# A change to a kernel

A Trainium2 kernel in Tile for eight cores. Each change is traced through the code before it is run; then its result is given, and at the end why.

## The inputs

From the reference program:

~~~python
D_MODEL = 1024
BATCH = 1
SEQ = 1024
DEPTH = 1
HEAD_DIM = 64
H_GROUP = D_MODEL // 128
W_GROUP = H_GROUP * HEAD_DIM
N_GROUPS = 3
D_MIX = N_GROUPS * W_GROUP
D_IN = N_GROUPS * 4 * W_GROUP + H_GROUP
CHUNK = 64
N_LEFT_CHUNKS = 8
BAND = (N_LEFT_CHUNKS + 1) * CHUNK
REL_CLIP = 128
Q_BLOCK = 128
EPS = 1e-6
kernel_name = "hymba_style_sb_chunk_fox_hybrid"
_drawn_inputs = setup_float32
def setup_float32(seed: int = 0) -> dict:
    key = jax.random.key(0)
    ks = jax.random.split(key, 10)
    f32 = jnp.float32
    x = jax.random.normal(ks[0], (BATCH, SEQ, D_MODEL), f32)
    norm_g = 1.0 + 0.02 * jax.random.normal(ks[1], (DEPTH, D_MODEL), f32)
    w_in = jax.random.normal(ks[2], (DEPTH, D_MODEL, D_IN), f32) * D_MODEL ** -0.5
    b_forget = 3.0 + 0.5 * jax.random.normal(ks[3], (DEPTH, H_GROUP), f32)
    q_norm_ch = 1.0 + 0.02 * jax.random.normal(ks[4], (DEPTH, HEAD_DIM), f32)
    k_norm_ch = 1.0 + 0.02 * jax.random.normal(ks[5], (DEPTH, HEAD_DIM), f32)
    q_norm_fox = 1.0 + 0.02 * jax.random.normal(ks[6], (DEPTH, HEAD_DIM), f32)
    k_norm_fox = 1.0 + 0.02 * jax.random.normal(ks[7], (DEPTH, HEAD_DIM), f32)
    rel_bias = 0.5 * jax.random.normal(ks[8], (DEPTH, H_GROUP, 2 * REL_CLIP + 1), f32)
    w_out = jax.random.normal(ks[9], (DEPTH, D_MIX, D_MODEL), f32) * D_MIX ** -0.5
    return {"x": x, "norm_g": norm_g, "w_in": w_in, "b_forget": b_forget,
            "q_norm_ch": q_norm_ch, "k_norm_ch": k_norm_ch,
            "q_norm_fox": q_norm_fox, "k_norm_fox": k_norm_fox,
            "rel_bias": rel_bias, "w_out": w_out}
def setup_float32(seed=0):
    import zlib
    import numpy as np
    out = dict(_drawn_inputs(seed))
    spreads = {}
    factors = {'norm_g': 6.671,
     'q_norm_ch': 8.0,
     'k_norm_ch': 8.0,
     'q_norm_fox': 8.0,
     'k_norm_fox': 8.0,
     'rel_bias': 3.834}
    for name, (base, spread) in spreads.items():
        noise = np.random.default_rng([zlib.crc32(name.encode()), seed]).standard_normal(out[name].shape)
        drawn = base * np.exp(spread * noise) if base else spread * noise
        out[name] = __import__('jax').numpy.asarray(drawn.astype(out[name].dtype))
    for name, factor in factors.items():
        out[name] = (out[name] * factor).astype(out[name].dtype)
    return out
def setup_inputs():
    return {k: jnp.asarray(v).astype(jnp.bfloat16) for k, v in setup_float32(0).items()}
~~~

## The kernel

This version passes the check below.

~~~python
import concourse.bass as bass
import concourse.tile as tile
from concourse import mybir
from concourse import replica_groups as rgs
BF = mybir.dt.bfloat16
FH = mybir.dt.float16
F32 = mybir.dt.float32
ALU = mybir.AluOpType
ACT = mybir.ActivationFunctionType
AX = mybir.AxisListType
NEG = -1.0e30
def input_shard_spec():
    return {}
def kernel(tc, ins, outs):
    nc = tc.nc
    x, w_in, w_out = ins["x"], ins["w_in"], ins["w_out"]
    out = outs[0]
    pid = nc.partition_id()
    S, D, NB = 1024, 1024, 8
    import contextlib
    with contextlib.ExitStack() as ctx:
        ctx.enter_context(nc.allow_non_contiguous_dma(reason="small strided parameter loads"))
        const = ctx.enter_context(tc.tile_pool(name="const", bufs=1))
        work = ctx.enter_context(tc.tile_pool(name="work", bufs=2))
        ps = ctx.enter_context(tc.tile_pool(name="ps", bufs=6, space=bass.MemoryType.PSUM))
        dram = ctx.enter_context(tc.tile_pool(name="dram", bufs=1, space=bass.MemoryType.DRAM))
        ET = mybir.EngineType
        MAN = {ET.Activation, ET.DVE, ET.PE, ET.Pool}
        ctx.enter_context(tc.manual_schedule(engines=MAN))
        def pst():
            return ps.tile([128, 512], F32, name="ps")
        def ptt(dt):
            return ps.tile([128, 1024], dt, name="pt", tag="pt", bufs=2)
        xall = const.tile([128, NB, D], BF, name="xall")
        xn = [xall[:, b, :] for b in range(NB)]
        wq = const.tile([128, 8, 129], BF, name="wq")
        wn = const.tile([128, 8, 256], BF, name="wn")
        wv = const.tile([128, 8, 384], BF, name="wv")
        def load_x(b, eng):
            eng.dma_start(out=xn[b], in_=x[0, b * 128:(b + 1) * 128, :])
        def load_w(dst, sec, n):
            col = pid * n + sec * 512
            nc.sync.dma_start(out=dst, in_=w_in[0, :, bass.ds(col, n)].rearrange("(k p) c -> p k c", p=128))
        gcol_b = const.tile([128, 8], BF, name="gcol_b")
        rb = const.tile([1, 257], BF, name="rb")
        load_x(0, nc.scalar)
        nc.scalar.dma_start(out=gcol_b[:], in_=ins["norm_g"][0, :].rearrange("(k p) -> p k", p=128))
        load_x(1, nc.scalar)
        load_x(2, nc.scalar)
        load_w(wq[:, :, 0:64], 0, 64)
        load_w(wq[:, :, 64:128], 1, 64)
        load_w(wq[:, :, 128:129], 12, 1)
        bfg_b = const.tile([128, 1], BF, name="bfg_b")
        nc.sync.dma_start(out=bfg_b[:], in_=ins["b_forget"][0:1, bass.ds(pid, 1)].to_broadcast([128, 1]))
        for b in range(3, 8):
            load_x(b, nc.sync)
        nc.sync.dma_start(out=rb[:], in_=ins["rel_bias"][0, bass.ds(pid, 1), :])
        for j, sec in enumerate((4, 5, 8, 9)):
            load_w(wn[:, :, 64 * j:64 * j + 64], sec, 64)
        gn_b = const.tile([128, 3], BF, name="gn_b")
        colv = lambda a: ins[a][0, :].rearrange("(p o) -> p o", o=1)
        nc.sync.dma_start(out=gn_b[0:64, 0:1], in_=colv("q_norm_ch"))
        nc.sync.dma_start(out=gn_b[64:128, 0:1], in_=colv("k_norm_ch"))
        nc.sync.dma_start(out=gn_b[0:64, 1:2], in_=colv("q_norm_fox"))
        nc.sync.dma_start(out=gn_b[0:64, 2:3], in_=colv("k_norm_fox"))
        for g in range(3):
            load_w(wv[:, :, 64 * g:64 * g + 64], 4 * g + 2, 64)
        for g in range(3):
            load_w(wv[:, :, 192 + 64 * g:192 + 64 * g + 64], 4 * g + 3, 64)
        def tri(name, dt, val_on, val_off, op, base, cm, step):
            t = const.tile([128, 128], dt, name=name)
            nc.gpsimd.memset(t[:], val_on)
            nc.gpsimd.affine_select(out=t[:], in_=t[:], pattern=[[step, 128]], compare_op=op,
                                    fill=val_off, base=base, channel_multiplier=cm)
            return t
        idb = tri("idb", BF, 1.0, 0.0, ALU.is_equal, 0, 1, -1)
        mhalf = const.tile([128, 4], F32, name="mhalf")
        nc.gpsimd.memset(mhalf[:], -0.5)
        warm = const.tile([128, 512], BF, name="warm")
        nc.vector.memset(warm[:], 0.0)
        idh = const.tile([128, 128], FH, name="idh")
        nc.vector.tensor_copy(idh[:], idb[:])
        gcol = const.tile([128, 8], F32, name="gcol")
        for _ in range(7):
            p = pst()
            nc.tensor.matmul(p[:], warm[:, 0:128], warm[:], start=True, stop=True)
        hT = const.tile([128, 8, S], BF, name="hT")
        ss = const.tile([128, 8], F32, name="ss")
        rr = const.tile([128, 8], F32, name="rr")
        rh = const.tile([128, 8], F32, name="rh")
        e64 = const.tile([128, 8], F32, name="e64")
        ms = const.tile([128, 8], F32, name="ms")
        def stats(b):
            sq = work.tile([128, D], BF, name="sqx")
            c = slice(b, b + 1)
            nc.scalar.activation(sq[:], xn[b], ACT.Square, accum_out=ss[:, c])
        def stats1(b):
            c = slice(b, b + 1)
            nc.gpsimd.tensor_scalar(ms[:, c], ss[:, c], 1.0 / D, 1e-6, op0=ALU.mult, op1=ALU.add)
            nc.gpsimd.tensor_tensor(rr[:, c], ms[:, c], mhalf[:, 0:1], op=ALU.pow)
        def stats2():
            nc.gpsimd.tensor_scalar(e64[:], ms[:], 64e-6, None, op0=ALU.mult)
            nc.gpsimd.tensor_scalar(rh[:], rr[:], 0.5, None, op0=ALU.mult)
        def xT(b):
            p = ptt(BF)
            for k in range(8):
                nc.tensor.transpose(p[:, k * 128:(k + 1) * 128], xn[b][:, k * 128:(k + 1) * 128], idb[:])
            nc.vector.tensor_copy(hT[:, :, b * 128:(b + 1) * 128], p[:].rearrange("p (k t) -> p k t", k=8))
        wqs = const.tile([128, 8, 129], FH, name="wqs")
        wns = const.tile([128, 8, 256], FH, name="wns")
        wvs = const.tile([128, 8, 384], FH, name="wvs")
        def scale_w(dst, src, ks=range(8), eng=None):
            for k in ks:
                if eng is None:
                    nc.vector.tensor_scalar(dst[:, k, :], src[:, k, :], gcol[:, k:k + 1], None, op0=ALU.mult)
                else:
                    eng.activation(dst[:, k, :], src[:, k, :], ACT.Copy, scale=gcol[:, k:k + 1])
        qk = {n: const.tile([66, S], FH, name=n) for n in ("qS", "kS", "qC", "kC", "qF", "kF")}
        qS, kS, qC, kC, qF, kF = (qk[n] for n in ("qS", "kS", "qC", "kC", "qF", "kF"))
        nS = const.tile([128, 8, 130], FH, name="nS")
        fl = const.tile([128, 8], F32, name="fl")
        bfg = const.tile([128, 1], F32, name="bfg")
        vv = const.tile([128, 8, 3, 64], BF, name="vv")
        sg = const.tile([128, 8, 192], F32, name="sg")
        def proj_sb(b):
            p = pst()
            for k in range(8):
                nc.tensor.matmul(p[:, 0:129], hT[:, k, b * 128:(b + 1) * 128], wqs[:, k, :],
                                 start=(k == 0), stop=(k == 7))
            nc.vector.tensor_scalar(nS[:, b, 0:129], p[:, 0:129], rr[:, b:b + 1], None, op0=ALU.mult)
        def sb_T(b):
            pt = pst()
            pv_ = pt[:].bitcast(FH) if hasattr(pt[:], "bitcast") else pt[:]
            for j in range(2):
                nc.tensor.transpose(pv_[:, j * 128:(j + 1) * 128], nS[:, b + j, 0:128], idh[:])
            cs = slice(b * 128, (b + 2) * 128)
            nc.vector.tensor_scalar(qS[0:64, cs], pv_[0:64, 0:256], -0.125, None, op0=ALU.mult)
            nc.scalar.activation(kS[0:64, cs], pv_[64:128, 0:256], ACT.Copy)
        pre = const.tile([128, 8], F32, name="fpre")
        zero8 = const.tile([128, 8], F32, name="zero8")
        def fox_scan():
            nc.scalar.activation(fl[:], nS[:, :, 128], ACT.Softplus, scale=-1.0, bias=bfg[:])
            nc.vector.memset(pre[:, 0:1], 0.0)
            nc.vector.tensor_tensor_scan(pre[:, 1:8], fl[:, 0:7], zero8[:, 0:7], 0.0, op0=ALU.add, op1=ALU.add)
        def fox_cum():
            p = pst()
            nc.tensor.matmul(p[:, 0:8], ucum[:], fl[:], start=True, stop=False)
            nc.tensor.matmul(p[:, 0:8], onesf[:], pre[:], start=False, stop=True)
            nc.vector.tensor_copy(nn[:, :, 256], p[:, 0:8])
            nc.vector.tensor_tensor(nn[:, :, 257], p[:, 0:8], nn[:, :, 256], op=ALU.subtract)
        st = {}
        nn = const.tile([128, 8, 258], FH, name="nn")
        def proj_norm(b):
            p = pst()
            for k in range(8):
                nc.tensor.matmul(p[:, 0:256], hT[:, k, b * 128:(b + 1) * 128], wns[:, k, :],
                                 start=(k == 0), stop=(k == 7))
            sq = work.tile([128, 256], F32, name="sqh")
            nc.scalar.activation(sq[:], p[:, 0:256], ACT.Square)
            st["q", b] = (p, sq)
        def norm_red(b):
            p, sq = st["q", b]
            r = work.tile([128, 8], F32, name="rsh", bufs=4)
            nc.vector.tensor_reduce(r[:, 0:4], sq[:].rearrange("p (g c) -> p g c", g=4), axis=AX.X, op=ALU.add)
            nc.gpsimd.tensor_scalar(r[:, 4:8], r[:, 0:4], e64[:, b:b + 1], None, op0=ALU.add)
            nc.gpsimd.tensor_tensor(r[:, 4:8], r[:, 4:8], mhalf[:], op=ALU.pow)
            st["n", b] = (p, r)
        def norm_mul(b):
            p, r = st["n", b]
            n = nn[:, b, :]
            nc.vector.tensor_tensor(n[:, 0:256].rearrange("p (g c) -> p g c", g=4),
                                    p[:, 0:256].rearrange("p (g c) -> p g c", g=4),
                                    r[:, 4:8].unsqueeze(2).to_broadcast([128, 4, 64]), op=ALU.mult)
        pN = {}
        def norm_T(b):
            n = nn[:, b, :]
            j = b % 2
            if j == 0:
                pN[b // 2] = (ptt(FH), ptt(FH))
            pc, pf = pN[b // 2]
            nc.tensor.transpose(pc[:, j * 128:(j + 1) * 128], n[:, 0:128], idh[:])
            nc.tensor.transpose(pf[0:64, j * 128:(j + 1) * 128], n[:, 128:192], idh[:])
            nc.tensor.transpose(pf[0:66, 256 + j * 128:256 + (j + 1) * 128], n[:, 192:258], idh[:])
        def norm_ev(b):
            pc, pf = pN[b // 2]
            cs = slice((b - 1) * 128, (b + 1) * 128)
            nc.scalar.activation(qC[0:64, cs], pc[0:64, 0:256], ACT.Copy, scale=gn[0:64, 0:1])
            nc.scalar.activation(kC[0:64, cs], pc[64:128, 0:256], ACT.Copy, scale=gn[64:128, 0:1])
            nc.vector.tensor_scalar(qF[0:64, cs], pf[0:64, 0:256], gn[0:64, 1:2], None, op0=ALU.mult)
            nc.vector.tensor_scalar(kF[:, cs], pf[0:66, 256:512], gn[0:66, 2:3], None, op0=ALU.mult)
        def proj_v(b):
            p = pst()
            for k in range(8):
                nc.tensor.matmul(p[:, 0:384], hT[:, k, b * 128:(b + 1) * 128], wvs[:, k, :],
                                 start=(k == 0), stop=(k == 7))
            nc.vector.tensor_scalar(vv[:, b, :, :].rearrange("p g c -> p (g c)"), p[:, 0:192], rr[:, b:b + 1], None,
                                    op0=ALU.mult)
            gr = work.tile([128, 192], F32, name="gr", bufs=3)
            nc.scalar.activation(gr[:], p[:, 192:384], ACT.Copy, scale=rh[:, b:b + 1])
            st["g", b] = gr
        def gate(b):
            gr = st["g", b]
            th = work.tile([128, 192], F32, name="th")
            nc.scalar.activation(th[:], gr[:], ACT.Tanh)
            nc.vector.scalar_tensor_tensor(sg[:, b, :], th[:], 1.0, gr[:], op0=ALU.add, op1=ALU.mult)
        def c0_of(hf, kb):
            return max(0, kb * 128 - hf * 512)
        nkb = lambda hf: 4 * hf + 4
        lp, wsb = {}, {}
        for hf in range(2):
            lp[hf] = const.tile([128, nkb(hf), 512], FH, name=f"lp{hf}")
            wsb[hf] = const.tile([128, nkb(hf), 512], BF, name=f"wsb{hf}")
        def sb_soft(hf, kb):
            c0 = c0_of(hf, kb)
            p = pst()
            q0 = hf * 512
            nc.tensor.matmul(p[:, c0:512], kS[:, kb * 128:(kb + 1) * 128], qS[:, q0 + c0:q0 + 512],
                             start=True, stop=True)
            nc.scalar.activation(lp[hf][:, kb, c0:512], p[:, c0:512], ACT.Softplus, scale=-1.0)
            if kb >= 4 * hf:
                d = lp[hf][:, kb, c0:c0 + 128]
                nc.gpsimd.affine_select(out=d, in_=d, pattern=[[1, 128]], compare_op=ALU.is_gt,
                                        fill=0.0, base=0, channel_multiplier=-1)
        sufs = {hf: const.tile([128, nkb(hf), 512], FH, name=f"suf{hf}") for hf in range(2)}
        def sb_suf(hf, kb):
            if kb == 0:
                return
            ns = sufs[hf]
            c0 = c0_of(hf, kb)
            if kb == nkb(hf) - 1:
                nc.vector.tensor_copy(ns[:, kb, c0:512], lp[hf][:, kb, c0:512])
            else:
                cp = c0_of(hf, kb + 1)
                nc.vector.tensor_tensor(ns[:, kb, cp:512], ns[:, kb + 1, cp:512], lp[hf][:, kb, cp:512], op=ALU.add)
                if cp > c0:
                    nc.vector.tensor_copy(ns[:, kb, c0:cp], lp[hf][:, kb, c0:cp])
        def sb_w(hf, kb):
            last = kb == nkb(hf) - 1
            c0 = c0_of(hf, kb)
            p = pst()
            q0 = hf * 512
            nc.tensor.matmul(p[:, c0:512], kS[:, kb * 128:(kb + 1) * 128], qS[:, q0 + c0:q0 + 512],
                             start=True, stop=False)
            if kb >= 4 * hf:
                nc.tensor.matmul(p[:, c0:c0 + 128], idb[:], mkq[:], start=False, stop=False)
            nc.tensor.matmul(p[:, c0:512], uinc[:], lp[hf][:, kb, c0:512], start=False, stop=last)
            if not last:
                cp = c0_of(hf, kb + 1)
                nc.tensor.matmul(p[:, cp:512], onesb[:], sufs[hf][:, kb + 1, cp:512], start=False, stop=True)
            nc.scalar.activation(wsb[hf][:, kb, c0:512], p[:, c0:512], ACT.Exp, scale=-1.0)
        def chunks_of(i, fox):
            if fox:
                return [list(range(c, min(c + 4, i + 1))) for c in range(0, i + 1, 4)]
            lo = max(0, i - 4)
            if i - lo == 4:
                return [[lo], list(range(lo + 1, i + 1))]
            return [list(range(lo, i + 1))]
        def att_z(i, fox):
            kt, qt = (kF, qF) if fox else (kC, qC)
            ch = chunks_of(i, fox)
            m = work.tile([128, 4], F32, name="mx", bufs=6)
            tiles = []
            for ci, bl in enumerate(ch):
                n = len(bl) * 128
                p = pst()
                adds = []
                for j, kb in enumerate(bl):
                    d = i - kb
                    cs = slice(j * 128, (j + 1) * 128)
                    if fox:
                        if d == 0:
                            adds.append((cs, idb[:], mc_qk[:]))
                    elif d == 1:
                        adds.append((slice(j * 128, (j + 2) * 128), idh[:], bb[:]))
                    elif d == 0 and j == 0:
                        adds.append((cs, idh[:], bb[:, 128:256]))
                    elif d == 4:
                        adds.append((cs, idb[:], mh4[:]))
                nc.tensor.matmul(p[:, 0:n], qt[:, i * 128:(i + 1) * 128], kt[:, bl[0] * 128:bl[0] * 128 + n],
                                 start=True, stop=not adds)
                for ai, (cs, l, r) in enumerate(adds):
                    nc.tensor.matmul(p[:, cs], l, r, start=False, stop=ai == len(adds) - 1)
                nc.vector.tensor_reduce(m[:, ci:ci + 1], p[:, 0:n], axis=AX.X, op=ALU.max, negate=True)
                tiles.append((p, n))
            if len(ch) == 2:
                nc.vector.tensor_tensor(m[:, 0:1], m[:, 0:1], m[:, 1:2], op=ALU.min)
            st[i, fox] = (m, tiles)
        den = const.tile([128, 8, 2], F32, name="den")
        def att_e(i, fox):
            m, tiles = st[i, fox]
            pr = work.tile([128, 1024], BF, name="pr", bufs=3)
            d = den[:, i, (1 if fox else 0):(2 if fox else 1)]
            o = 0
            for ci, (p, n) in enumerate(tiles):
                acc = d if ci == 0 else m[:, 2:3]
                nc.scalar.activation(pr[:, o:o + n], p[:, 0:n], ACT.Exp, bias=m[:, 0:1], accum_out=acc)
                o += n
            st["e", i, fox] = (pr, o, m, len(tiles))
        def att_t(i, fox):
            pr, o, m, nt = st["e", i, fox]
            d = den[:, i, (1 if fox else 0):(2 if fox else 1)]
            pt = ptt(BF)
            for j in range(o // 128):
                nc.tensor.transpose(pt[:, j * 128:(j + 1) * 128], pr[:, j * 128:(j + 1) * 128], idb[:])
            if nt == 2:
                nc.vector.tensor_tensor(d, d, m[:, 2:3], op=ALU.add)
            nc.vector.reciprocal(d, d)
            pT = work.tile([128, 1024], BF, name="pT", bufs=4)
            if fox:
                nc.vector.tensor_copy(pT[:, 0:o], pt[:, 0:o])
            else:
                nc.scalar.activation(pT[:, 0:o], pt[:, 0:o], ACT.Copy)
            st[i, fox] = pT
        PIECES = [[4, 5], [6, 7], [2, 3], [0, 1]]
        piece_of = {i: (pi, pc.index(i)) for pi, pc in enumerate(PIECES) for i in pc}
        mixed = [const.tile([128, len(pc), 192], BF, name=f"mixed{pi}") for pi, pc in enumerate(PIECES)]
        def pv(i):
            hf = i // 4
            late = i < 3
            if not late:
                for g in range(2):
                    gg = sg[:, i, 64 + 64 * g:128 + 64 * g]
                    nc.gpsimd.tensor_scalar(gg, gg, den[:, i, g:g + 1], None, op0=ALU.mult)
            cs = slice((i - 4 * hf) * 128, (i + 1 - 4 * hf) * 128)
            p = pst()
            for kb in range(i + 1):
                nc.tensor.matmul(p[:, 0:64], wsb[hf][:, kb, cs], vv[:, kb, 0, :], start=(kb == 0), stop=(kb == i))
            for fox in (False, True):
                pT = st[i, fox]
                lo = 0 if fox else max(0, i - 4)
                oc = slice(128, 192) if fox else slice(64, 128)
                for kb in range(lo, i + 1):
                    nc.tensor.matmul(p[:, oc], pT[:, (kb - lo) * 128:(kb - lo + 1) * 128],
                                     vv[:, kb, 2 if fox else 1, :], start=(kb == lo), stop=(kb == i))
            pi, j = piece_of[i]
            if late:
                nc.vector.tensor_tensor(mixed[pi][:, j, 0:64], p[:, 0:64], sg[:, i, 0:64], op=ALU.mult)
                for g in range(2):
                    c = slice(64 + 64 * g, 128 + 64 * g)
                    nc.vector.scalar_tensor_tensor(mixed[pi][:, j, c], p[:, c], den[:, i, g:g + 1], sg[:, i, c],
                                                   op0=ALU.mult, op1=ALU.mult)
            else:
                nc.vector.tensor_tensor(mixed[pi][:, j, :], p[:, 0:192], sg[:, i, :], op=ALU.mult)
        wo = const.tile([128, 12, D], BF, name="wo")
        ng = [8 // len(pc) for pc in PIECES]
        xr = [const.tile([128, 1024 // g], BF, name=f"xr{pi}") for pi, g in enumerate(ng)]
        recv = [const.tile([16 * len(pc), 8, 192], BF, name=f"recv{pi}") for pi, pc in enumerate(PIECES)]
        oall = [xall[:, pc[0]:pc[0] + len(pc), :].rearrange("p a n -> p (a n)").rearrange("p (r f) -> p r f", r=8)
                for pc in PIECES]
        RG = [list(range(8))]
        def late_loads():
            for g in range(3):
                for b2 in range(2):
                    i0 = 3 * b2 + g
                    t0, h = i0 // 2, i0 % 2
                    src = w_out[0, g * 512:(g + 1) * 512, :].rearrange("(a b c) n -> b c a n", b=2, c=64)
                    nc.sync.dma_start(out=wo[h * 64:h * 64 + 64, t0:t0 + 10:3, :], in_=src[b2])
            for pi, pc in enumerate(PIECES):
                w = 1024 // ng[pi]
                n = 16 * len(pc)
                for g in range(ng[pi]):
                    xs = x[0, pc[0] * 128:(pc[-1] + 1) * 128, g * w:(g + 1) * w].rearrange("(m r) f -> r m f", r=8)
                    nc.sync.dma_start(out=xr[pi][g * n:(g + 1) * n, :],
                                      in_=xs[bass.ds(pid, 1)].rearrange("o m f -> (o m) f"))
        cc_ = []
        def open_exchanges():
            cc_.append(ctx.enter_context(tc.collective(
                replica_groups=RG, shared_outs=[r[:] for r in recv] + [xall[:]], sems=2 * len(PIECES))))
        def exchange(pi):
            cc = cc_[0]
            s0 = cc.sems[pi]
            inc = cc.remote_dma_broadcast_einops(recv[pi][:], mixed[pi][:], remote_sem=s0,
                                                 rearrange="R (p S) b f -> S (b p) R f", sizes={"S": 8})
            cc.wait_inc(s0, inc, acquire=[recv[pi][:]])
        mTs = {}
        def out_T(pi):
            M = 16 * len(PIECES[pi])
            rv = recv[pi][:].rearrange("p r f -> p (r f)")
            mTs[pi] = []
            for h in range(2):
                p = ptt(BF)
                mT = const.tile([128, 6, M], BF, name=f"mT{pi}{h}")
                for t in range(6):
                    c = (6 * h + t) * 128
                    nc.tensor.transpose(p[:, t * M:(t + 1) * M], rv[:, c:c + 128], idb[0:M, 0:M])
                if h == 0:
                    nc.vector.tensor_copy(mT[:].rearrange("p t m -> p (t m)"), p[:, 0:6 * M])
                else:
                    nc.scalar.activation(mT[:].rearrange("p t m -> p (t m)"), p[:, 0:6 * M], ACT.Copy)
                mTs[pi].append(mT)
        def out_proj(pi):
            M = 16 * len(PIECES[pi])
            G, W = ng[pi], 1024 // ng[pi]
            ob = const.tile([128, W], BF, name=f"ob{pi}")
            pp = pst()
            for t in range(12):
                for n in range(G):
                    nc.tensor.matmul(pp[M * n:M * n + M, 0:W], mTs[pi][t // 6][:, t % 6, :], wo[:, t, n * W:(n + 1) * W],
                                     start=(t == 0), stop=(t == 11), tile_position=(0, M * n))
            nc.vector.tensor_tensor(ob[:], pp[:, 0:W], xr[pi][:], op=ALU.add)
            return ob
        def gather(pi, ob):
            cc = cc_[0]
            s1 = cc.sems[len(PIECES) + pi]
            for arm in tc.SwitchCoreId([ET.Pool], n=128):
                rank = arm.logical % 8
                base = arm.logical - rank
                phys = [rgs.logical_to_physical_core_id(base + r, arm.node_id_4) for r in range(8)]
                to = rgs.PhysicalAddress.from_phys(phys[0], node_id=arm.node_id_4)
                masks = [rgs.get_dma_mask_from_physical(p, phys[0]) for p in phys]
                cc.remote_dma(oall[pi][:, rank, :], ob[:], remote_sem=s1, pid=to.pnc, routing_id=to.rid,
                              dma_engine_mask=masks[rank])
                if rank == 0:
                    cc.wait_inc(s1, sum(bin(m).count("1") for m in masks), acquire=[oall[pi]])
            pc = PIECES[pi]
            W = 1024 // ng[pi]
            n = 16 * len(pc)
            for g in range(ng[pi]):
                eng = nc.sync if g % 2 == 0 or pi < len(PIECES) - 1 else nc.scalar
                eng.dma_start(out=out[0, pc[0] * 128:(pc[-1] + 1) * 128, g * W:(g + 1) * W]
                              .rearrange("(m r) f -> m r f", r=8),
                              in_=oall[pi][g * n:(g + 1) * n, :, :])
        def ctri(t, val_on, val_off, op, base, cm, step):
            nc.gpsimd.memset(t[:], val_on)
            nc.gpsimd.affine_select(out=t[:], in_=t[:], pattern=[[step, 128]], compare_op=op,
                                    fill=val_off, base=base, channel_multiplier=cm)
        uinc = const.tile([128, 128], FH, name="uinc")
        ucum = const.tile([128, 128], F32, name="ucum")
        onesf = const.tile([128, 128], F32, name="onesf")
        onesb = const.tile([128, 128], FH, name="onesb")
        flip = const.tile([128, 128], FH, name="flip")
        mkq = const.tile([128, 128], BF, name="mkq")
        mc_qk = const.tile([128, 128], BF, name="mc_qk")
        mh4 = const.tile([128, 128], BF, name="mh4")
        gn = const.tile([128, 3], F32, name="gn")
        rbc = const.tile([1, 1], F32, name="rbc")
        ext = const.tile([1, 512], FH, name="ext")
        extd = dram.tile([1, 512], FH, name="extd")
        tt = const.tile([128, 256], FH, name="tt")
        bb = const.tile([128, 256], FH, name="bb")
        nc.vector.memset(ext[:], 0.0)
        for n in ("qS", "kS", "qC", "kC"):
            nc.vector.memset(qk[n][64:66, :], 0.0)
        build = [
            lambda: ctri(uinc, 1.0, 0.0, ALU.is_ge, 0, 1, -1),
            lambda: ctri(ucum, 1.0 / 64, 0.0, ALU.is_ge, 0, -1, 1),
            lambda: (nc.gpsimd.memset(onesf[:], 1.0 / 64), nc.gpsimd.memset(onesb[:], 1.0)),
            lambda: nc.gpsimd.memset(qF[64:66, :], 64.0),
            lambda: nc.gpsimd.memset(gn[64:66, 1:3], 1.0),
            lambda: ctri(flip, 1.0, 0.0, ALU.is_equal, -127, 1, 1),
            lambda: ctri(mkq, 0.0, -NEG, ALU.is_gt, 0, -1, 1),
            lambda: ctri(mc_qk, 0.0, NEG, ALU.is_ge, 0, 1, -1),
            lambda: (nc.gpsimd.memset(mh4[:], 0.0), nc.gpsimd.memset(mh4[64:128, 0:64], NEG)),
        ]
        def load_bias():
            nc.vector.tensor_copy(rbc[:], rb[:, 256:257])
            nc.vector.tensor_scalar(ext[:, 0:257], rb[:], rbc[:], None, op0=ALU.subtract)
            nc.sync.dma_start(out=extd[:], in_=ext[:])
            e0 = extd[0:1, 1:2]
            nc.sync.dma_start(out=tt[:], in_=bass.AP(tensor=e0.tensor, offset=e0.offset, ap=[[1, 128], [1, 256]]))
        def build_bb():
            p = pst()
            nc.tensor.matmul(p[:, 0:128], tt[:, 128:256], flip[:], start=True, stop=True)
            nc.tensor.matmul(p[:, 128:256], tt[:, 0:128], flip[:], start=True, stop=True)
            nc.vector.tensor_copy(bb[:], p[:, 0:256])
            nc.vector.memset(bb[0:64, 192:256], -60000.0)
        def gains():
            nc.vector.tensor_copy(gn[0:64, 0:2], gn_b[0:64, 0:2])
            nc.vector.tensor_scalar(gn[64:128, 0:1], gn_b[64:128, 0:1], 8.0, None, op0=ALU.mult)
            nc.vector.tensor_scalar(gn[0:64, 2:3], gn_b[0:64, 2:3], 8.0, None, op0=ALU.mult)
        soft0 = [(0, kb) for kb in range(3, -1, -1)]
        soft1 = [(1, kb) for kb in range(7, -1, -1)]
        scr = const.tile([1, 2], F32, name="scr")
        for b in range(4):
            stats(b)
        for b in range(8):
            xT(b)
            stats1(b)
            build[b]()
            if b == 7:
                build[8]()
            if b + 4 < 8:
                stats(b + 4)
            if b == 2:
                nc.vector.tensor_copy(gcol[:], gcol_b[:])
                scale_w(wqs, wq)
                nc.vector.tensor_scalar(bfg[:], bfg_b[:], -1.0, None, op0=ALU.mult)
                for _ in range(6):
                    p = pst()
                    nc.tensor.matmul(p[:], warm[:, 0:128], warm[:], start=True, stop=True)
            if b == 3:
                nc.scalar.activation(scr[:, 0:1], bfg[0:1, :], ACT.Softplus)
            if b >= 3:
                proj_sb(b - 3)
            if b in (5, 7):
                sb_T(b - 5)
        stats2()
        proj_sb(5)
        proj_sb(6)
        proj_sb(7)
        scale_w(wns, wn, range(5))
        scale_w(wns, wn, range(5, 8), nc.scalar)
        sb_soft(*soft0[0])
        sb_soft(*soft0[1])
        sb_T(4)
        proj_norm(0)
        sb_T(6)
        norm_red(0)
        load_bias()
        late_loads()
        nc.vector.memset(zero8[:], 0.0)
        gains()
        fox_scan()
        proj_norm(1)
        sb_soft(*soft0[2])
        sb_soft(*soft0[3])
        fox_cum()
        pend = []
        todo = list(soft1)
        for u in range(2, 9):
            if u >= 3:
                norm_mul(u - 3)
            norm_red(u - 1)
            for h in pend:
                sb_suf(*h)
            if u == 6:
                build_bb()
            if u >= 5:
                scale_w(wvs, wv, range(2 * u - 10, 2 * u - 8))
            if u < 8:
                proj_norm(u)
            if u >= 3:
                norm_T(u - 3)
                if u % 2 == 0:
                    norm_ev(u - 3)
            now = [todo.pop(0) for _ in range(0 if u == 8 else 2 if u in (5, 7) else 1)]
            for h in now:
                sb_soft(*h)
            pend = now
            if u == 8:
                nc.scalar.activation(scr[:, 1:2], scr[:, 0:1], ACT.Exp)
        norm_mul(6)
        norm_mul(7)
        def NT():
            norm_T(6)
            norm_T(7)
            norm_ev(7)
        units = [(i, fox) for i in (4, 5, 6, 7, 3, 2, 1, 0) for fox in (False, True)]
        V = lambda b: (lambda: proj_v(b))
        W = lambda hf, kb: (lambda: sb_w(hf, kb))
        G = lambda b: (lambda: gate(b))
        P = lambda i: (lambda: pv(i))
        X = lambda pi: (lambda: exchange(pi))
        def OM(pi):
            return lambda: gather(pi, out_proj(pi))
        OT = lambda pi: (lambda: out_T(pi))
        U = lambda: [sb_suf(*h) for h in soft0]
        fill = {
            0: [NT, W(1, 7), W(1, 6), W(1, 5), W(1, 4)],
            1: [W(1, 3), W(1, 2), V(1)],
            2: [G(0), G(1), W(1, 1), W(1, 0), V(2), V(4)],
            3: [G(2), G(4), V(3)],
            4: [G(3), P(4), V(5), U],
            5: [G(5), V(6)],
            6: [P(5), X(0), G(6), V(7)],
            7: [P(6), G(7), W(0, 3), W(0, 2)],
            8: [W(0, 1), W(0, 0), OT(0)],
            9: [P(7), X(1), OM(0)],
            10: [],
            11: [P(3)],
            12: [],
            13: [P(2), X(2), OT(1)],
            14: [OM(1)],
            15: [P(1)],
        }
        open_exchanges()
        proj_v(0)
        att_z(*units[0])
        for u, un in enumerate(units):
            att_e(*un)
            if u == 0:
                for f in fill[u]:
                    f()
            if u + 1 < len(units):
                att_z(*units[u + 1])
            if u > 0:
                for f in fill[u]:
                    f()
            att_t(*un)
        pv(0)
        exchange(3)
        out_T(2)
        OM(2)()
        out_T(3)
        OM(3)()
~~~

## The check

Each version is built for the chip and then run in the instruction-level simulator with its race detector on. The run must end, and the outputs must be finite and agree with the reference within bounds. A version can fail by a data race, a semaphore race, a deadlock, NaN or inf, wrong values, a read of memory that it has not written, or a refusal by the build. The simulator fills memory that was never written with NaN and refuses most reads of bytes that still belong to an earlier tile. Tile gives a tile its slot at its first write; tiles of one tag take their slots in the order in which the code first writes them, while other ready work may be reordered; a deadlock over slots is found when the kernel is built.

## Change 1, to the kernel above

~~~diff
--- before.py
+++ after.py
@@ -388,17 +388,22 @@
                 else:
                     nc.scalar.activation(mT[:].rearrange("p t m -> p (t m)"), p[:, 0:6 * M], ACT.Copy)
                 mTs[pi].append(mT)
-        def out_proj(pi):
+        pps = {}
+        def out_proj(pi, t0, t1):
             M = 16 * len(PIECES[pi])
             G, W = ng[pi], 1024 // ng[pi]
-            ob = const.tile([128, W], BF, name=f"ob{pi}")
-            pp = pst()
-            for t in range(12):
+            if t0 == 0:
+                pps[pi] = pst()
+            pp = pps[pi]
+            for t in range(t0, t1):
                 for n in range(G):
                     nc.tensor.matmul(pp[M * n:M * n + M, 0:W], mTs[pi][t // 6][:, t % 6, :], wo[:, t, n * W:(n + 1) * W],
                                      start=(t == 0), stop=(t == 11), tile_position=(0, M * n))
+            if t1 < 12:
+                return
+            ob = const.tile([128, W], BF, name=f"ob{pi}")
             nc.vector.tensor_tensor(ob[:], pp[:, 0:W], xr[pi][:], op=ALU.add)
-            return ob
+            gather(pi, ob)
         def gather(pi, ob):
             cc = cc_[0]
             s1 = cc.sems[len(PIECES) + pi]
@@ -551,45 +556,53 @@
         G = lambda b: (lambda: gate(b))
         P = lambda i: (lambda: pv(i))
         X = lambda pi: (lambda: exchange(pi))
-        def OM(pi):
-            return lambda: gather(pi, out_proj(pi))
+        C = lambda pi, t0, t1: (lambda: out_proj(pi, t0, t1))
         OT = lambda pi: (lambda: out_T(pi))
         U = lambda: [sb_suf(*h) for h in soft0]
         fill = {
             0: [NT, W(1, 7), W(1, 6), W(1, 5), W(1, 4)],
             1: [W(1, 3), W(1, 2), V(1)],
-            2: [G(0), G(1), W(1, 1), W(1, 0), V(2), V(4)],
-            3: [G(2), G(4), V(3)],
-            4: [G(3), P(4), V(5), U],
-            5: [G(5), V(6)],
-            6: [P(5), X(0), G(6), V(7)],
-            7: [P(6), G(7), W(0, 3), W(0, 2)],
+            2: [V(2), V(4), G(0), G(1), W(1, 1), W(1, 0)],
+            3: [V(3), G(2), G(4)],
+            4: [V(5), P(4), G(3), U],
+            5: [V(6), G(5)],
+            6: [P(5), X(0), V(7), G(6)],
+            7: [P(6), W(0, 3), W(0, 2), G(7)],
             8: [W(0, 1), W(0, 0), OT(0)],
-            9: [P(7), X(1), OM(0)],
-            10: [],
-            11: [P(3)],
-            12: [],
-            13: [P(2), X(2), OT(1)],
-            14: [OM(1)],
-            15: [P(1)],
+            9: [P(7), X(1)],
+            10: [C(0, 0, 6)],
+            11: [P(3), C(0, 6, 9)],
+            12: [C(0, 9, 12), OT(1)],
+            13: [P(2), X(2), C(1, 0, 3)],
+            14: [C(1, 3, 6)],
+            15: [P(1), C(1, 6, 9)],
         }
         open_exchanges()
         proj_v(0)
         att_z(*units[0])
-        for u, un in enumerate(units):
-            att_e(*un)
+        nz, ne = 1, 0
+        for u in range(len(units)):
+            if ne <= u:
+                att_e(*units[u])
+                ne = u + 1
             if u == 0:
                 for f in fill[u]:
                     f()
-            if u + 1 < len(units):
-                att_z(*units[u + 1])
+            ahead = u + 2 if u < 8 else u + 3
+            while nz < min(ahead, len(units)):
+                att_z(*units[nz])
+                nz += 1
             if u > 0:
                 for f in fill[u]:
                     f()
-            att_t(*un)
+            if u >= 5 and ne < len(units):
+                att_e(*units[ne])
+                ne += 1
+            att_t(*units[u])
+        out_proj(1, 9, 12)
         pv(0)
         exchange(3)
         out_T(2)
-        OM(2)()
+        out_proj(2, 0, 12)
         out_T(3)
-        OM(3)()
+        out_proj(3, 0, 12)
~~~

### Trace

1. Hunks in the diff's order.
 - Hunk 1: `out_proj(pi)` becomes `out_proj(pi, t0, t1)`. The `pst()` tile is kept in `pps[pi]`, `ob` is made only when `t1` is 12, and `gather(pi, ob)` is called inside. It touches PSUM tag "ps" (6 slots), `mTs`, `wo`, `xr`, and the gather semaphores `cc.sems[4+pi]`.
 - Hunk 2a: `OM` is replaced by `C`.
 - Hunk 2b: in `fill` entries 2 to 7, `V` moves ahead of `G`. This touches work tags "gr" (`bufs=3`) and "th" (`bufs=2`), plus `sg`, `vv` and "ps".
 - Hunk 2c: `fill` entries 9 to 15 spread the out projection and move `OT(1)` from 13 to 12.
 - Hunk 2d: the unit loop runs `att_z` up to two units ahead from u=8, and `att_e` one unit ahead from u=5. This touches "ps", "mx" (6), "pr" (3), "pT" (4), "pt" (2) and `den`.
 - Hunk 2e: the tail calls `out_proj(1, 9, 12)`, `out_proj(2, 0, 12)` and `out_proj(3, 0, 12)`.

2. Split accumulation, hunk 1. `start=(t == 0)` and `stop=(t == 11)` use the absolute `t`, so `C(0, 0, 6)`, `C(0, 6, 9)` and `C(0, 9, 12)` cover t = 0..11 once. Piece 1 runs 0..3, 3..6, 6..9 and 9..12, also once each. M = 16·2 = 32, G = 4 and W = 256, so the four groups write partitions 0-31, 32-63, 64-95 and 96-127 of one bank. Does one group's start flag wipe another's partial sum? The Trainium skill (PSUM) says the cleared zero region is the bank times the quadrants written, and that groups in different quadrants are independent. Other matmuls between the parts use other live tiles, hence other banks. The accumulation closes correctly. `gather` is defined later in the enclosing function but before any call, so the name resolves.

3. "ps" slots with the tile held open. Units 0 to 7 own two score tiles each, units 8 to 15 own one.
 - u=0: `att_e(0)` frees two, and `att_z(1)` takes two.
 - u=5: `att_z(6)` takes two, the fill takes transients, then `att_e(6)` frees two.
 - u=8: `ahead` = 11, so `att_z(9)` and `att_z(10)` hold two; `W` adds one transient.
 - u=10: units 11 and 12 hold two and `pps[0]` makes three.
 - u=11: after `att_e(11)`, units 12 and 13, `pps[0]`, and the `pv(3)` tile make four.
 - u=13: units 14 and 15, `pv(2)`, then `pps[1]`: at most four.
 - End: `out_proj(1, 9, 12)` closes `pps[1]` before `pv(0)`.
 The maximum is below 6. Even in strict rotation, only three tiles follow `pps[0]` before its close (`att_z(13)`, `pv(3)`, `att_z(14)`).

4. The "pr", "mx" and "pT" tags. From u=5, `att_e(u+1)` comes before `att_t(u)`, so two `pr` tiles live against 3. `m` tiles at u=8: units 9 and 10, against 6. `pT`: units 0, 1, 2 and 3 fill four slots by the end of u=3, and `P(4)` at u=4 frees two before `att_t(4)`. At u=6, units 2 to 5 are live and `P(5)` comes before `att_t(6)`. At u=7 `P(6)` comes before `att_t(7)`, and at u=9 `P(7)` runs with units 6, 7, 8 live. All fit.

5. The "gr" tag, hunk 2b. The allocation is `gr = work.tile([128, 192], F32, name="gr", bufs=3)` in `proj_v`, first written by `nc.scalar.activation(gr[:], p[:, 192:384], ACT.Copy, scale=rh[:, b:b + 1])`. Its readers are in `gate`: `nc.scalar.activation(th[:], gr[:], ACT.Tanh)` and the `scalar_tensor_tensor` into `sg`. Nothing else reads it, so a slot returns only after that block's `gate`.
 Old order: `proj_v(0)` (1 live), `V(1)` at u=1 (2), `G(0), G(1)` at u=2 (0), `V(2), V(4)` (2), `G(2), G(4)` at u=3 (0), `V(3)` (1). The peak was 2.
 New order: `proj_v(0)` before the loop (1), `V(1)` at u=1 (2), then fill 2 is `[V(2), V(4), G(0), G(1), ...]`. `V(2)` makes 3 and `V(4)` asks for a fourth. No `G` occurs in fill 0 or fill 1, so nothing has been freed.

6. Can the fourth write still proceed? The question is whether `gate(0)` may run before the `V(4)` copy. Both the `V(4)` copy into `gr` and the Tanh of `gate(0)` are `nc.scalar` instructions. The kernel enters `tc.manual_schedule(engines=MAN)`, with `ET.Activation` and `ET.DVE` in `MAN`, so these engines keep code order. The `V(4)` copy stands ahead of the Tanh of `gate(0)`, and it waits for a slot that `gate(0)`'s Tanh and the DVE product after it would be the first to release. The Trainium skill (PSUM page) also gives ScalarE's queue as strict FIFO, so the chip offers no overtaking. Could the fourth tile use other memory? Tiles of one tag share `bufs` slots, and the call fixes 3. The cycle is: `V(4)` copy needs the release of a `gr` slot, in code order first that of block 0; that release needs `gate(0)`; `gate(0)` stands behind the `V(4)` copy on the Activation engine.

7. The later `gr` counts, for completeness, if fill 2 were passed: fill 3 `[V(3), G(2), G(4)]` peaks at 3 (blocks 2, 4, 3). Fill 4 `V(5)` makes 2, then `G(3)`. Fill 5 `V(6)` makes 2, then `G(5)`. Fill 6 `V(7)` makes 2. Only fill 2 exceeds three. "th" is written and consumed within one `gate`, so its two slots suffice.

8. Data readiness elsewhere. `P(4)` at u=4 needs `sg[:, 4]`, made by `G(4)` at u=3; `P(5)` at u=6 needs `G(5)` at u=5; `P(6)` at u=7 needs `G(6)` at u=6; `P(7)` at u=9 needs `G(7)` at u=7. `pv(4)` reads `vv` blocks 0..4, and `V(3)` is in fill 3. `pv(7)` needs `V(7)`, in fill 6. All written in time. `den` columns are per (i, fox), so an early `att_e` writes a column that no pending `pv` of another block reads.

9. Exchange and "pt" order. `X(1)` at u=9 comes before `OT(1)` at u=12, and `X(0)` at u=6 before `OT(0)` at u=8. `out_T` evacuates each `ptt` right after filling it, so two "pt" slots serve. Gathers stay in order 0, 1, 2, 3, each piece on its own semaphore. No finding here.

10. Weighing. The accumulation, score-tile and exchange changes hold. The one fault is in the reordered fill 2: four `gr` tiles are wanted with three slots, and the first release lies behind the fourth write on the same in-order engine. It depends on no timing and is met while slots are assigned, so the build should report a deadlock before any value is computed. The remaining doubt is whether the scheduler would let the ready Tanh pass the blocked copy, which manual order on Activation speaks against.

Verdict before the run: it deadlocks (chance of passing: 5 in 100).

### Result

The version deadlocked.

~~~text
concourse.bass_interp.DeadlockException: Deadlock detected!
Tile gr_933 (needed by I-934, InstActivation from kernel.py::199) is waiting for a slot of tag 'gr' (without tag= or offset=, a tile's tag is its name) of pool 'work' (bufs=3); all of that tag's slots are held by gr_785, gr_887, gr_921.
Tile ps_969 (needed by I-970, InstMatmult from kernel.py::279) is waiting for a slot of tag 'ps' (without tag= or offset=, a tile's tag is its name) of pool 'ps' (bufs=6); all of that tag's slots are held by ps_903, ps_906, ps_923, ps_941, ps_946, ps_965.
If the tiles on a line above must be live at the same time, raise bufs= for their tag or give some of them another tag.
Core 0, ins I-936, InstActivation from kernel.py::204 deadlocked waiting for instruction I-934, InstActivation from kernel.py::199 to start in instruction I-936
Core 0, ins I-937, InstTensorScalarPtr from kernel.py::205 deadlocked waiting for instruction I-936, InstActivation from kernel.py::204 to complete in instruction I-937
Core 0, ins I-939, InstActivation from kernel.py::204 deadlocked waiting for instruction I-936, InstActivation from kernel.py::204 to start in instruction I-939
Core 0, ins I-940, InstTensorScalarPtr from kernel.py::205 deadlocked waiting for instruction I-939, InstActivation from kernel.py::204 to complete in instruction I-940
Core 0, ins I-940, InstTensorScalarPtr from kernel.py::205 deadlocked waiting for instruction I-937, InstTensorScalarPtr from kernel.py::205 to start in instruction I-940
Core 0, ins I-945, InstActivation from kernel.py::250 deadlocked waiting for instruction I-939, InstActivation from kernel.py::204 to start in instruction I-945
Core 0, ins I-950, InstActivation from kernel.py::250 deadlocked waiting for instruction I-945, InstActivation from kernel.py::250 to start in instruction I-950
Core 0, ins I-957, InstTensorTensor from kernel.py::306 deadlocked waiting for instruction I-940, InstTensorScalarPtr from kernel.py::205 to start in instruction I-957
[cut]
~~~

## Trying a fix

Step 5 found it, and step 6 closed the cycle: `gr_933`, the `V(4)` copy I-934, wants a slot while `gr_785`, `gr_887` and `gr_921` hold all three, and the Tanh I-936 queues behind it. The `ps_969` line follows from that stall. The repair supplies a fourth `gr` slot, which keeps the reordered fill.

~~~diff
--- before.py
+++ after.py
@@ -196,5 +196,5 @@
             nc.vector.tensor_scalar(vv[:, b, :, :].rearrange("p g c -> p (g c)"), p[:, 0:192], rr[:, b:b + 1], None,
                                     op0=ALU.mult)
-            gr = work.tile([128, 192], F32, name="gr", bufs=3)
+            gr = work.tile([128, 192], F32, name="gr", bufs=4)
             nc.scalar.activation(gr[:], p[:, 192:384], ACT.Copy, scale=rh[:, b:b + 1])
             st["g", b] = gr
~~~

Blocks 0, 1, 2 and 4 then fit together; `G(0)` and `G(1)` return two slots, and fill 3 peaks at three. The extra slot costs 768 bytes per partition, against a rough SBUF total near 198 KiB of about 208. In code order the score tiles, `pps` and transients stay within six, `pr` within three and `pT` within four, so no second slot cycle should appear. A hidden race in the longer-held accumulation or the later gathers remains a small risk. Chance of passing: 88 in 100.

The patched version passed the check.

The run confirms that four `gr` slots end the deadlock, and with it the wait on `ps_969`. The patch cures the fault: it keeps the new fill order and every overlap, and gives up only 768 bytes per partition. It does not confirm the forecast's rough total near 198 KiB, only that the tiles fit, and the patched version was not run on a chip.

## Why change 1 failed

A slot returns only after its tile's last access, so the peak of live tiles in code order must fit `bufs` where writer and reader share an engine that `manual_schedule(engines=MAN)` keeps in code order. The rule rests on the code and the message. Before the change, `G(0), G(1)` stood before `V(2), V(4)` and at most two `gr` tiles were live.

On a chip. The build stops while the instructions are being ordered, so no program exists and nothing reaches a chip.

The trace in hindsight. The verdict was right, for the reported cause found in steps 5 and 6. Step 3's "ps" counts hold: they are of tiles live together in code order, and the six slots in the message were held only because the `gr` block kept their readers from running. Step 1 is false in a detail: `fill` entry 7 has no `V`, and there the two `W` calls move ahead of `G(7)`. The pass of the patched version bears out "ps", the split accumulation and the tail for the simulator, though no run tested those hunks alone.

To carry over. When a change moves producers ahead of the consumers that free their tiles, count the live tiles of each tag against its `bufs` at every trip, and check whether the first release stands behind the blocked write on the same in-order engine, or behind anything else that waits for that write.
